# A change to a kernel

A Trainium2 kernel in raw Bass. Each change is traced through the code before it is run; then its result is given, and at the end why.

## The inputs

From the reference program:

~~~python
D_MODEL = 1024
BATCH = 1
SEQ = 1024
DEPTH = 2
N_MIXERS = 3
POOL_WINDOWS = (2, 4, 8, 16)
POOL_GROUPS = len(POOL_WINDOWS)
POOL_GROUP_DIM = D_MODEL // POOL_GROUPS
SGU_CHUNK = 128
SGU_WIDTH = D_MODEL
SGU_HEAD_DIM = 128
SGU_HEADS = SGU_WIDTH // SGU_HEAD_DIM
MLA_HEADS = 16
MLA_Q_LORA = 256
MLA_KV_LORA = 128
MLA_NOPE = 128
MLA_ROPE = 64
MLA_V = 128
ROPE_THETA = 10000.0
Q_BLOCK = 128
D_FF = 4 * D_MODEL
RMS_EPS = 1e-6
LN_EPS = 1e-5
MAX_POS_OFFSET = 4096
N_POOL_LAYERS = len(range(0, DEPTH, N_MIXERS))
N_SGU_LAYERS = len(range(1, DEPTH, N_MIXERS))
N_MLA_LAYERS = len(range(2, DEPTH, N_MIXERS))
DEPTH_2 = 1
GRID_W = 64
HEAD_DIM = 64
D_MIX = D_MODEL
A_HEADS = 8
A_KV_HEADS = 2
B_HEADS = 8
A_WIDTH = A_HEADS * HEAD_DIM
A_KV_WIDTH = A_KV_HEADS * HEAD_DIM
B_WIDTH = B_HEADS * HEAD_DIM
SPLITS = (A_WIDTH, A_KV_WIDTH, A_KV_WIDTH, A_WIDTH, B_WIDTH, B_WIDTH, B_WIDTH, B_WIDTH)
D_IN = sum(SPLITS)
AXIS_DIM = HEAD_DIM // 2
ROPE_PAIRS = AXIS_DIM // 2
def setup_inputs(seed=0):
    out = dict(first_inputs(seed))
    for name, value in second_inputs(seed + 1).items():
        if name != "x":
            out[name + "_2"] = value
    return out
def setup_inputs(seed=0):
    import zlib
    import numpy as np
    out = dict(_drawn_inputs(seed))
    spreads = {}
    factors = {'sgu_ln_g': 4.222,
     'sgu_ln_b': 8.0,
     'sgu_b_s': 2.808,
     'norm_gain_2': 8.0,
     'q_norm_a_2': 8.0,
     'k_norm_a_2': 8.0,
     'na_rpb_2': 35.89,
     'final_norm_gain_2': 7.776}
    for name, (base, spread) in spreads.items():
        noise = np.random.default_rng([zlib.crc32(name.encode()), seed]).standard_normal(out[name].shape)
        drawn = base * np.exp(spread * noise) if base else spread * noise
        out[name] = __import__('jax').numpy.asarray(drawn.astype(out[name].dtype))
    for name, factor in factors.items():
        out[name] = (out[name] * factor).astype(out[name].dtype)
    return out
~~~

## The kernel

This version passes the check below. Parts that the changes do not touch are left out, as marked.

~~~python
import concourse.bass as bass
import numpy as np
from concourse import mybir
F32 = mybir.dt.float32
F32R = mybir.dt.float32r
ALU = mybir.AluOpType
ACT = mybir.ActivationFunctionType
AX_X = mybir.AxisListType.X
P = 128
S = 1024
D = 1024
KT = D // P
NH = 2
H = S // NH
F = 4 * D
UC = 256
UNIT = KT * UC
CHUNKS = F // UC
FT = UC // P
MODS = 6 * KT
STAGES = 4
A_BANKS, D_BANKS = 2, 4
WINDOWS = (2, 4, 8, 16)
HD = 64
QT = S // P
GRID = 64
# ... lines 27 to 62 left out
    def add(self, **more):
        for name, k in more.items():
            self.n[name] += k
# ... lines 66 to 85 left out
def reach(eng, sem, count):
    if not isinstance(count, int) or count > 0:
        eng.wait_ge(sem, count)
def build(nc, x_in, cols_in, const_in, ada_w, pool_w, sgu_in, sgu_ws, sgu_bs, sgu_out, w1, w2,
          rope_in, mask_in, w_in2, rpb, w_out2, out):
    top = [(nc.sbuf_base + 31) // 32 * 32]
    def sb(name, shape, dt=F32, at=None):
        size = 4 * int(np.prod(shape[1:]))
        where = top[0] if at is None else at
        if at is None:
            top[0] += (size + 31) // 32 * 32
        assert where + size <= nc.sbuf_usable_end, name
        return nc.alloc_sbuf_tensor_at(name, shape, dt, offset=where)
    cols = sb("cols", [P, NCOLS])
    const = sb("const", [P, NCONST])
    ones = sb("ones", [P, P])
    epsc = sb("epsc", [P, 3])
    root = sb("root", [P, 1])
    c_act = sb("c_act", [P, KT])
    mod = sb("mod", [P, 2, MODS])
    gain = sb("gain", [P, 5, KT])
    pg = sb("pg", [P, KT])
    std = sb("std", [P, 4])
    std1 = sb("std1", [P, NH, 4])
# ... lines 110 to 113 left out
    X = sb("X", [P, KT, S])
    h_at = top[0]
    Hhi = sb("Hhi", [P, KT, S], F32R)
    Hlo = sb("Hlo", [P, KT, S], F32R)
    m_at = top[0]
    Mhi = sb("Mhi", [P, 2, FT, S], F32R)
    Mlo = sb("Mlo", [P, 2, FT, S], F32R)
    Whi = sb("Whi", [P, 2, UNIT], F32R)
    Wlo = sb("Wlo", [P, 2, UNIT], F32R)
    stage = sb("stage", [P, STAGES, UNIT])
    t_at = top[0]
# ... lines 125 to 129 left out
    acc_at = top[0] = t_at + 16 * S
    acc = sb("acc", [P, D])
    SUM2 = sb("SUM2", [P, H], at=m_at)
    Vhi = sb("Vhi", [P, 2, KT, P], F32R, at=t_at)
    Vlo = sb("Vlo", [P, 2, KT, P], F32R, at=t_at + 4 * 2 * S)
    ws = sb("ws", [P, KT, P], at=acc_at)
    bs = sb("bs", [P, KT, P])
    WShi = sb("WShi", [P, 2, P], F32R)
    WSlo = sb("WSlo", [P, 2, P], F32R)
    V = sb("V", [P, KT, D], at=m_at)
    bstat = sb("bstat", [P, KT, 2, 6], at=t_at)
# ... lines 141 to 159 stand in the diff
    QX = nc.dram_tensor("q_heads", (2, 16, HD, S), F32).ap()
    KX = nc.dram_tensor("k_heads", (2, 12, HD, S), F32).ap()
    VX = nc.dram_tensor("v_heads", (12, S, 2, HD), F32).ap()
    NF, NI = 14 * GRID, 9 * GRID
    BX = nc.dram_tensor("position_bias", (8, P, NF + NI), F32).ap()
    OH = sb("OH", [P, SLOTS, H], F32R, at=m_at)
    OL = sb("OL", [P, SLOTS, H], F32R, at=m_at + 4 * SLOTS * H)
    TA3 = sb("TA3", [P, 3, H], at=x_at + 20 * S)
    rope = sb("rope", [P, 2, S], at=acc_at)
# ... lines 169 to 183 left out
    PE_ = sb("probs", [P, 2, S], at=t_at)
# ... lines 185 to 193 left out
    PS_ALL = nc.alloc_psum_tensor("banks", [P, 8, H], F32)
    A, Dn, B6, B7 = PS_ALL[:, 0:2, :], PS_ALL[:, 2:6, :], PS_ALL[:, 6, :], PS_ALL[:, 7, :]
    SB_, TP, OB = PS_ALL[:, 0:4, :], PS_ALL[:, 4:6, :], PS_ALL[:, 6:8, :]
    def col(name):
        a, b = COLS[name]
        return cols[:, a:b]
    def con(name):
        a, b = CONST[name]
        return const[:, a:b]
    def half(hf):
        return slice(hf * H, (hf + 1) * H)
    def stats(hf):
        return (B6, A[:, 1, :])[hf]
    def pair_of(hf, v):
        return stats(hf)[:, 0:8].rearrange("p (t v) -> p v t", v=2)[:, v, :]
# ... lines 209 to 212 left out
    def adds(order, i):
        return sum(1 <= tile(order, n)[1] < KT - 1 for n in range(i + 1))
    def complete(order, hf):
# ... lines 216 to 225 stand in the diff
    cols_loaded, const_loaded = sem("cols_loaded"), sem("const_loaded")
    x_loaded = [sem(f"x_loaded{k}") for k in range(KT)]
    stage_in = [sem(f"stage_filled{i}") for i in range(STAGES)]
    unit_done = sem("unit_done")
    w_hi = sem("weight_hi")
    a_ready, a_free = sem("a_ready"), sem("a_free")
    d_ready, d_free = sem("d_ready"), sem("d_free")
    tb_ready = sem("tb_ready")
    ta_ready = sem("ta_ready")
    hi_done, lo_done = sem("hi_done"), sem("lo_done")
    sq_done, sum_done, stat_done = sem("square_done"), sem("sum_done"), sem("stat_done")
    g_sq_ready = sem("g_sq_ready")
    std_ready, both_ready, std1_ready = sem("std_ready"), sem("both_ready"), sem("std1_ready")
    x_rescaled = sem("x_rescaled")
    r1_own, r1_ready = sem("r1_own"), sem("r1_ready")
# ... lines 241 to 250 stand in the diff
    ws_loaded, ws_masked, bs_ready = sem("ws_loaded"), sem("ws_masked"), sem("bs_ready")
    x_stored, x_back, x_back_first = sem("x_stored"), sem("x_back"), sem("x_back_first")
    bs_own, row_sum = sem("bs_own"), sem("row_sum")
# ... lines 254 to 272 left out
    po_ready, out_done = sem("pooled_ready"), sem("out_done")
    def src_in(w, c):
        return w.rearrange("(k p) n -> p k n", p=P)[:, :, bass.ds(c * UC, UC)]
    def src_w2(l, c):
        return w2[l].rearrange("(q p) n -> p q n", p=P)[:, bass.ds(c * FT, FT), :]
    def src_ada(l, cc, q):
        return ada_w[l].rearrange("(k p) n -> p k n", p=P)[:, 2 * q:2 * q + 2, bass.ds(cc * D, D)]
# ... lines 280 to 297 left out
    def walk(eng, parts):
        do = {**dict.fromkeys(STEPS, nothing), **parts}
        T = Tally()
        def ada(l, cc, q):
            do["ada"](T, l, cc, q)
            T.add(u=1, ada=1)
        def mods(l, cc):
            do["mods"](T, l, cc)
            T.add(mod=1)
        def split(src, kind=None):
# ... lines 308 to 332 left out
        def count_norm(dual=False):
            T.add(q=2 * KT, s=0 if dual else 12, st=2 * KT if dual else 4, n=2)
        do["start"](T)
# ... lines 336 to 342 stand in the diff
                step("up", nxt, A4, par, first)
            def down(par, nxt, ahead=4):
                step("down", nxt, D16, mod[:, l, 5 * KT:6 * KT], par, ahead)
            def passes(first, count, with_ada):
                def body(i):
                    for half_pass in range(2):
                        c = 2 * (i + first) + half_pass
                        if with_ada:
                            ada(1, i, 2 * half_pass)
# ... lines 352 to 377 left out
        T.add(sp=1)
# ... lines 379 to 396 left out
        T.add(h=2 * KT)
# ... lines 398 to 405 left out
        T.add(sp=1)
        norm(4)
        ahead = [src_in(w_in2, c) for c in range(1, 13)] + [src_in(w_out2, c) for c in range(4)] + [LOADED] * 2
        for T.lead in range(2):
            do["ahead"](T, ahead[T.lead])
        T.lead = 2
# ... lines 412 to 416 left out
        T.add(c=-1)
        do["v_a"](T)
        T.add(a=2)
        do["vals"](T, 0, P, P)
        stores("vals", 0, P, P)
        T.add(c=1, d=8, o=8, ol=8)
# ... lines 423 to 443 left out
        T.add(h=2 * KT)
# ... lines 445 to 448 left out
        T.add(x=2 * KT)
# ... lines 450 to 452 left out
    def load_head(eng, T, kind, i, e, what, ahead=0):
# ... lines 454 to 470 left out
        if what == "q":
            src = QX[:, bass.ds(head, 1), :, :].rearrange("s h p n -> s (h p) n")
        else:
            src = KX["kh kl".split().index(what), bass.ds(kv, 1), :, :].broadcast_to([2, HD, S])
        for s in range(2):
            eng.dma_start(buffer[s * HD:(s + 1) * HD, e, :].bitcast(F32), src[s]).then_inc(qk_loaded[e], 16)
# ... lines 477 to 479 left out
    with block:
        @block.sync
        def _(sync):
            def load(T, src):
                if src is LOADED:
                    return
                s = (T.n["u"] + T.lead) % STAGES
                reach(sync, unit_done, T("u", 1 - STAGES + T.lead))
                sync.dma_start(stage[:, s, :].rearrange("p (a n) -> p a n", a=src.shape[1]),
                               src).then_inc(stage_in[s], 16)
            def start(T):
                sync.dma_start(cols[:], cols_in).then_inc(cols_loaded, 16)
            def opening(T):
                for k in range(KT):
# ... lines 494 to 506 stand in the diff
            def spill(T):
                if T("sp") == 1:
                    sync.wait_ge(x_back_first, 16 * FT)
                    sync.wait_ge(x_back, 16 * (KT - FT))
                for k in range(KT):
                    sync.wait_ge(d_free, T("d", KT + k + 1 - 16))
                    sync.dma_start(x_saved[k * P:(k + 1) * P, :], X[:, k, :]).then_inc(x_stored, 16)
            def spatial(T):
                sync.wait_ge(unit_done, T("u"))
                sync.wait_ge(mod_done, T("mod"))
# ... lines 517 to 519 left out
            def resplit(T):
                sync.wait_ge(x_stored, 16 * KT * T("sp"))
                for k in range(KT):
                    sync.wait_ge(lo_done, T("h", KT + k + 1))
                    sync.dma_start(X[:, k, :], x_saved[k * P:(k + 1) * P, :]).then_inc(x_back_first if k < FT else x_back, 16)
            def store(T, i, n_dma, lo, pairs):
# ... lines 526 to 528 left out
                for dst, src in pairs:
                    sync.dma_start(dst, src).then_inc(slot_stored[(T.n["o"] + i) % SLOTS], 16)
# ... lines 531 to 583 left out
            def position_bias(h):
                for par in range(2):
                    for row, n, at in ((1 - par, 14, 0), (3 - par, 9, NF)):
                        src = bass.AP(rpb.tensor, (h * 15 + row) * 127 + 63, [[127, n], [-1, GRID], [1, GRID]])
# ... lines 588 to 597 left out
            def finish(T):
                sync.wait_ge(d_free, T("d"))
                for hf in range(NH):
                    for k in range(KT):
                        reach(sync, x_scaled, T("x", KT * hf + k + 1 - 16))
                        sync.dma_start(out[k * P:(k + 1) * P, half(hf)], X[:, k, half(hf)]).then_inc(out_done, 16)
                sync.wait_ge(out_done, 16 * KT * NH)
# ... lines 605 to 609 left out
        def _(pool):
            def start(T):
                nc.gpsimd.memset(ones[:], 1.0).then_inc(set_ready, 1)
                nc.gpsimd.memset(epsc[:, 0:1], EPS).then_inc(set_ready, 1)
                nc.gpsimd.memset(epsc[:, 1:2], LN_EPS).then_inc(set_ready, 1)
                nc.gpsimd.memset(epsc[:, 2:3], EPS * EPS).then_inc(set_ready, 1)
                nc.gpsimd.memset(PH[:, :, 0:PAD], 0.0).then_inc(set_ready, 1)
                nc.gpsimd.memset(PS[:, :, 0:PAD], 0.0).then_inc(set_ready, 1)
                pool.wait_ge(set_ready, 6)
# ... lines 619 to 622 left out
            def add_squares(T, order, i):
# ... lines 624 to 627 left out
                pool.wait_ge(sq_done, T("q", i + 1))
# ... lines 629 to 635 left out
            def constant_term():
                pool.wait_ge(const_loaded, 16)
                pool.wait_ge(own_window, 4)
                nc.gpsimd.tensor_tensor(window[:], window[:], con("invc")[:, 15:64:16], ALU.mult).then_inc(own_window, 1)
                pool.wait_ge(own_window, 5)
                nc.gpsimd.tensor_tensor(window[:], window[:], ones[:, 0:4], ALU.subtract).then_inc(own_window, 1)
                pool.wait_ge(own_window, 6)
                pool.wait_ge(mod_done, 1)
                nc.gpsimd.tensor_tensor(shift[:].rearrange("p (g d) -> p g d", d=2),
# ... lines 645 to 693 stand in the diff
            def down(T, gate, par, ahead, then=None):
                if then not in (None, 4):
                    for i in range(2 * KT):
# ... lines 697 to 700 left out
            def heads(T, what, j, nf):
                if T.n["r"] == 0:
                    pool.wait_ge(lo_done, T("h"))
# ... lines 704 to 711 left out
            def spatial(T):
                pool.wait_ge(ws_loaded, 32)
                for h in range(KT):
                    nc.gpsimd.tensor_tensor(ws[:, h, :], ws[:, h, :], con("tri"), ALU.mult).then_inc(ws_masked, 1)
            def scale(T, u, kind):
                pool.wait_ge(rd_done, T("v", u + 1))
                pool.sem_inc(sums_seen, 1)
                row = PE_[:, u % 2, 0:width(kind, u)]
# ... lines 720 to 778 left out
        def _(act):
            def start(T):
                act.wait_ge(cols_loaded, 16)
                nc.scalar.activation(c_act[:], col("c"), ACT.Silu).then_inc(c_ready, 1)
            def split(T, src):
# ... lines 784 to 787 left out
                nc.scalar.activation(Whi[:, T.n["w"] % 2, :], stage[:, s, :], ACT.Copy).then_inc(w_hi, 1)
            def square(T, order, i, dual=False, flip=0):
# ... lines 790 to 801 left out
                nc.scalar.activation(SQ[:, i % 2, :], X[:, k ^ flip, half(hf)], ACT.Square).then_inc(sq_done, 1)
            def deviation(T, order, hf, dual=False):
                act.wait_ge(set_ready, 6)
                act.wait_ge(stat_done, T("st", complete(order, hf) if dual else 2 * hf + 2))
                reach(act, rstd_own, T("n", hf))
                if dual:
                    nc.scalar.activation(std1[:, hf, :], pair_of(hf, 0), ACT.Sqrt, scale=1.0 / D,
                                         bias=epsc[:, 0:1]).then_inc(std1_ready, 1)
                    act.wait_ge(both_ready, hf + 1)
                source = both[:] if dual else stats(hf)[:, 0:4]
                nc.scalar.activation(std[:], source, ACT.Sqrt, scale=1.0 / D,
                                     bias=epsc[:, 2:3] if dual else epsc[:, 0:1]).then_inc(std_ready, 1)
            def norm_hi(T, which, n):
                hf, k = n // KT, n % KT
                shift = 0.0 if which == 4 else mod[:, which // 2, (which % 2) * 3 * KT + k:(which % 2) * 3 * KT + k + 1]
                act.wait_ge(tb_ready, T("b", n + 1))
                nc.scalar.activation(Hhi[:, k, half(hf)], NB[:, n % 4, :], ACT.Identity, bias=shift).then_inc(hi_done, 1)
            def completed(T, order, i, at, then):
                act.wait_ge(d_free, at)
                square(T, order, i, then == 4, 6 if then == 1 else 0)
                if order == "down":
                    if i == 10:
                        deviation(T, order, 0, then == 4)
# ... lines 825 to 843 stand in the diff
                act.wait_ge(row_ready, cc + 1)
                act.wait_ge(unit_done, 4 * cc + 4)
                for h in range(2):
                    nc.scalar.activation((rows[0:1, cc, half(h)] if cc < 2 else row2[0:1, 0, half(h)]),
                                         row_bank(cc, h), ACT.Copy).then_inc(row_copied, 1)
# ... lines 849 to 877 stand in the diff
                for i in range(4 * j, 4 * j + 4):
                    completed(T, "project", i, i + 1, 1)
            def norm(T, which, order):
# ... lines 881 to 891 left out
            def project(T, j, gate, first, then=None):
                if j == 0 and then is not None:
                    act.wait_ge(set_ready, 6)
# ... lines 895 to 898 left out
            def up(T, par, first):
                for hf in range(NH):
                    for f in range(FT):
                        i = hf * FT + f
                        act.wait_ge(a_ready, T("a", i + 1))
                        if first and i == 0:
                            act.wait_ge(lo_done, T("h"))
                        reach(act, ta_ready, T("t", i - 1))
                        nc.scalar.activation(TB[:, i % 2, :], A[:, i % 2, :], ACT.Relu).then_inc(a_free, 1)
                        act.wait_ge(a_free, T("a", i + 1))
                        act.wait_ge(lo_done, T("h", i - 1))
                        nc.scalar.activation(TA[:, i % 2, :], TB[:, i % 2, :], ACT.Square).then_inc(ta_ready, 1)
                        act.wait_ge(ta_ready, T("t", i + 1))
                        nc.scalar.activation(Mhi[:, par, f, half(hf)], TA[:, i % 2, :], ACT.Copy).then_inc(hi_done, 1)
            def values(T, j):
                for i in range(KT):
                    act.wait_ge(a_ready, T("a", i + 1))
                    nc.scalar.activation(V[:, i, j * UC:(j + 1) * UC], A[:, i % 2, 0:UC], ACT.Gelu).then_inc(a_free, 1)
# ... lines 917 to 978 left out
            def plain(T, what, head):
                for i in range(4):
                    slot = slot_for(T, i)
                    act.wait_ge(d_ready, T("d", i + 1))
                    nc.scalar.activation(OH[:, slot, :], Dn[:, i, :], ACT.Copy,
                                         scale=HD ** -0.5 if what == "q" else 1.0).then_inc(out_hi, 1)
# ... lines 985 to 1007 left out
            def probs_hi(T, u, kind):
                for g, first, m in banks(width(kind, u)):
# ... lines 1010 to 1012 left out
                    nc.scalar.activation(probs_t(PTh, u, kind, first, m), TP[:, g, 0:m * P]
                                         .rearrange("p (k q) -> p k q", q=P), ACT.Copy).then_inc(th_done, 1)
            def lower_half(T, g):
                act.wait_ge(o_ready, T("vg", g + 1))
                reach(act, os_done, T("vg", g - 1))
                nc.scalar.activation(OT[0:HD, g % 2, :], OB[HD:P, g % 2, :], ACT.Copy).then_inc(ot_done, 1)
# ... lines 1019 to 1039 left out
        def _(dve):
# ... lines 1041 to 1043 left out
                instruction.then_inc(dve_own, 1)
                dve.wait_ge(dve_own, own[0])
            def start(T):
                dve.wait_ge(c_ready, 1)
# ... lines 1048 to 1054 stand in the diff
                if q == 0:
                    nc.vector.tensor_scalar(out=acc[:], in0=stage[:, s, 0:D], scalar1=c_act[:, 0:1], scalar2=None,
                                            op0=ALU.mult).then_inc(ada_half, 1)
                else:
                    nc.vector.scalar_tensor_tensor(out=acc[:], in0=stage[:, s, 0:D], scalar=c_act[:, 2 * q:2 * q + 1],
                                                   in1=acc[:], op0=ALU.mult, op1=ALU.add).then_inc(ada_half, 1)
                dve.wait_ge(ada_half, T("ada", 1))
                nc.vector.scalar_tensor_tensor(out=acc[:], in0=stage[:, s, D:2 * D],
                                               scalar=c_act[:, 2 * q + 1:2 * q + 2], in1=acc[:], op0=ALU.mult,
                                               op1=ALU.add).then_inc(unit_done, 1)
# ... lines 1065 to 1071 stand in the diff
                if first == 0:
                    dve.wait_ge(w_hi, T("w", 1 + w - T.n["w"]))
                at = slice(first * UNIT // 2, after * UNIT // 2)
                ins = nc.vector.tensor_tensor(Wlo[:, w % 2, at], stage[:, u % STAGES, at],
                                              Whi[:, w % 2, at].bitcast(F32), ALU.subtract)
                if after == 2:
                    ins.then_inc(unit_done, 1)
            def make_gain(T, which):
                if which == 4:
# ... lines 1081 to 1084 left out
                    nc.vector.tensor_tensor(gain[:, 4, :], col("final_g"), col("gain2"), ALU.mult).then_inc(gain_ready, 1)
                    return
                l, sc = which // 2, (which % 2) * 3 * KT + KT
                dve.wait_ge(mod_done, T("mod"))
# ... lines 1089 to 1091 left out
            def invert(T, hf, dual=False):
# ... lines 1093 to 1102 left out
                dve.wait_ge(std_ready, T("n", hf + 1))
                reach(dve, rstd_ready, T("n", hf))
                nc.vector.reciprocal(rstd[:], std[:]).then_inc(rstd_own, 1)
            def opening(T):
# ... lines 1107 to 1122 stand in the diff
                dve.wait_ge(set_ready, 6)
                dve.wait_ge(tb_ready, 2 * n + 2)
                for j in range(group + 1):
                    chained(nc.vector.tensor_tensor(PS[:, j % 2, PAD:], last[:, PAD:],
                                                    last[:, PAD - reach_back:PAD + S - reach_back], ALU.add))
                    last, reach_back = PS[:, j % 2, :], 2 * reach_back
                chained(nc.vector.scalar_tensor_tensor(out=PO[:, k, :], in0=last[:, PAD:],
                                                       scalar=1.0 / WINDOWS[group], in1=PH[:, n % 2, PAD:],
                                                       op0=ALU.mult, op1=ALU.subtract))
                chained(nc.vector.tensor_tensor(PF[:], last[:, PAD:PAD + 16],
                                                con("invc")[:, group * 16:(group + 1) * 16], ALU.mult))
                nc.vector.tensor_tensor(PO[:, k, 0:16], PF[:], PH[:, n % 2, PAD:PAD + 16],
                                        ALU.subtract).then_inc(po_ready, 1)
            def first_mods(count, *columns):
# ... lines 1137 to 1168 stand in the diff
                    dve.wait_ge(d_ready, i + 1)
                    nc.vector.scalar_tensor_tensor(out=X[:, k, half(hf)], in0=Dn[:, i % D_BANKS, :],
                                                   scalar=pg[:, k:k + 1], in1=X[:, k, half(hf)],
                                                   op0=ALU.mult, op1=ALU.add).then_inc(d_free, 1)
            def split_lo(T, i, out_lo, out_hi):
                dve.wait_ge(hi_done, T("h", i + 1))
                nc.vector.tensor_tensor(out_lo, TA[:, i % 2, :], out_hi.bitcast(F32),
                                        ALU.subtract).then_inc(lo_done, 1)
            def norm_scaled(T, which, n):
# ... lines 1178 to 1182 left out
                nc.vector.scalar_tensor_tensor(out=NB[:, n % 4, :], in0=X[:, k, half(hf)],
                                               scalar=gain[:, which, k:k + 1], in1=(B7, Dn[:, 0, :])[hf],
                                               op0=ALU.mult, op1=ALU.mult).then_inc(tb_ready, 1)
            def norm_lo(T, which, n):
                hf, k = n // KT, n % KT
                shift = 0.0 if which == 4 else mod[:, which // 2, (which % 2) * 3 * KT + k:(which % 2) * 3 * KT + k + 1]
                dve.wait_ge(hi_done, T("h", n + 1))
                nc.vector.scalar_tensor_tensor(out=Hlo[:, k, half(hf)], in0=NB[:, n % 4, :], scalar=shift,
                                               in1=Hhi[:, k, half(hf)].bitcast(F32), op0=ALU.add,
                                               op1=ALU.subtract).then_inc(lo_done, 1)
# ... lines 1193 to 1233 left out
            def spatial(T):
                dve.wait_ge(ws_loaded, 32)
                dve.wait_ge(row_sum, 1)
                for h in range(KT):
                    bank = (B6, B7)[h // 4]
# ... lines 1239 to 1264 left out
            def mix(T, j):
                for h in range(2):
                    head = 2 * j + h
                    for hf in range(NH):
# ... lines 1269 to 1272 left out
                        bank = Dn[:, i % D_BANKS, :]
# ... lines 1274 to 1374 left out
            def row_maxima(T, u, kind, n):
# ... lines 1376 to 1379 left out
                else:
# ... lines 1381 to 1387 left out
                    bank = SB_[:, 2 * (u % 2):2 * (u % 2) + 2, :].rearrange("p b n -> p (b n)")[:, 0:n]
# ... lines 1389 to 1451 left out
        def _(pe):
            def product(out_bank, hi_lo_w, hi_lo_x, start, stop):
                (whi, wlo), (xhi, xlo) = hi_lo_w, hi_lo_x
                nc.tensor.matmul(out_bank, whi, xhi, start=start, stop=False)
                nc.tensor.matmul(out_bank, whi, xlo, start=False, stop=False)
                return nc.tensor.matmul(out_bank, wlo, xhi, start=False, stop=stop)
            def weights(T, at):
                c = T.n["c"] % 2
                return Whi[:, c, at:at + P], Wlo[:, c, at:at + P]
            def start(T):
                pe.wait_ge(set_ready, 6)
            def ada(T, l, cc, q):
                pass
# ... lines 1465 to 1471 stand in the diff
                ins.then_inc(ada_sum, 1)
            def stat(T, hf, squares, start, stop, weights=None):
                rhs = ones[:, 0:1] if weights is None else weights
                n = rhs.shape[-1]
                for t in range(4):
                    ins = nc.tensor.matmul(stats(hf)[:, n * t:n * t + n], squares[:, t * P:(t + 1) * P], rhs,
# ... lines 1478 to 1482 left out
            def eighth(T, order, hf):
                i = complete(order, hf) - 1
                pe.wait_ge(sq_done, T("q", i + 1))
                stat(T, hf, SQ[:, i % 2, :], False, True)
            def both_stats(T, i):
                hf, k = tile("down", i)
                pe.wait_ge(sq_done, T("q", i + 1))
                pe.wait_ge(g_sq_ready, 2)
                stat(T, hf, SQ[:, i % 2, :], k == 0, k == KT - 1, g_sq[:, k, :])
            def spread(T, hf, bank):
                pe.wait_ge(rstd_own, T("n", hf + 1))
                if T.n["n"] == 0:
                    pe.wait_ge(const_loaded, 16)
                along_columns(bank).then_inc(rstd_ready, 1)
# ... lines 1497 to 1514 left out
            def ada_rows(u):
                cc, q = u // 4, u % 4
                if u == 0:
                    pe.wait_ge(c_ready, 1)
                if u == 8:
                    pe.wait_ge(x_std, 2)
                pe.wait_ge(stage_in[u % STAGES], 16 * (u // STAGES + 1))
                for k in range(2):
                    for h in range(2):
                        ins = nc.tensor.matmul(row_bank(cc, h), c_act[:, 2 * q + k:2 * q + k + 1],
                                               stage[:, u % STAGES, k * D + h * H:k * D + (h + 1) * H],
                                               start=q + k == 0, stop=q + k == 4)
                        if q == 3 and k == 1 and h == 0:
# ... lines 1528 to 1554 stand in the diff
                    both_stats(T, 15)
                else:
                    first_seven(T, order, 1)
                    eighth(T, order, 1)
                if order == "project":
                    pe.wait_ge(tb_ready, T("b"))
                    spread(T, 0, B7)
                spread(T, 1, Dn[:, 0, :])
            def pool_group(T, j):
                g = 3 - j
                for i in range(4):
# ... lines 1566 to 1594 stand in the diff
                    for f in range(FT):
                        i = hf * FT + f
                        reach(pe, a_free, T("a", i - A_BANKS + 1))
                        for k in range(KT):
                            if first and f == 0:
                                pe.wait_ge(lo_done, T("h", hf * KT + k + 1 - 2 * KT))
                            ins = product(A[:, i % A_BANKS, :], weights(T, k * UC + f * P),
                                          (Hhi[:, k, half(hf)], Hlo[:, k, half(hf)]), k == 0, k == KT - 1)
                        ins.then_inc(a_ready, 1)
            def down(T, gate, par, ahead, then=None):
                pe.wait_ge(unit_done, T("uc"))
                for hf in range(NH):
                    for k in range(KT):
                        i = hf * KT + k
                        reach(pe, d_free, T("d", i - D_BANKS + 1))
                        for f in range(FT):
                            if i == 0:
                                pe.wait_ge(lo_done, T("h", -ahead))
# ... lines 1613 to 1617 left out
            def spatial(T):
                pe.wait_ge(ws_masked, KT)
                pe.wait_ge(tb_ready, T("b"))
# ... lines 1621 to 1623 left out
            def values(T, j):
                pe.wait_ge(unit_done, T("uc"))
                c = T.n["c"] % 2
                for i in range(KT):
                    reach(pe, a_free, T("a", i - A_BANKS + 1))
                    for k in range(KT):
                        if j == 0:
                            pe.wait_ge(lo_done, T("h", KT * (i // 4) + k + 1 - 2 * KT))
# ... lines 1632 to 1713 left out
                        ins = nc.tensor.matmul(B6[:, t * P:(t + 1) * P], HX[:, t, :], con("ident"),
                                               start=True, stop=True)
# ... lines 1716 to 1730 left out
            def vals(T, head, at, n):
                pe.wait_ge(unit_done, T("uc"))
                c = T.n["c"] % 2
                for i in range(QT):
# ... lines 1735 to 1742 left out
                    tok, bank = slice(i * P, (i + 1) * P), Dn[:, i % D_BANKS, 0:n]
# ... lines 1744 to 1749 left out
            def scores(T, u, kind, n, before):
# ... lines 1751 to 1758 left out
                for at in range(0, n, H):
                    m = min(H, n - at)
                    bank = SB_[:, 2 * (u % 2) + at // H, 0:m]
# ... lines 1762 to 1772 left out
                        ins = nc.tensor.transpose(TP[:, g, k * P:(k + 1) * P], PE_[:, u % 2, a:a + P], con("ident"))
# ... lines 1774 to 1813 left out
def constants():
    ident = np.eye(P, dtype=np.float32)
# ... lines 1816 to 1826 left out
def rope_tables():
    t = np.arange(S)
    inv = np.float32(10000.0) ** (-np.arange(16, dtype=np.float32) * np.float32(2.0 / 32))
    row = (t // GRID).astype(np.float32)[:, None] * inv
# ... lines 1831 to 1876 left out
~~~

## The check

Each version is built for the chip and then run in the instruction-level simulator with its race detector on. The run must end, and the outputs must be finite and agree with the reference within bounds. A version can fail by a data race, a semaphore race, a deadlock, NaN or inf, wrong values, a read of memory that it has not written, or a refusal by the build. The simulator fills memory that was never written with NaN and refuses most reads of bytes that still belong to an earlier tile.

## Change 1, to the kernel above

~~~diff
--- before.py
+++ after.py
@@ -141,19 +141,16 @@
     mv = sb("mv", [P, KT, 2])
     vstd = sb("vstd", [P, KT])
     vrs = sb("vrs", [P, KT])
-    PW = sb("PW", [P, UNIT], at=acc_at)
+    PW = sb("PW", [P, UNIT], at=m_at + 32 * S)
     PO = sb("PO", [P, KT, S], at=h_at + 4 * KT * S)
-    XSQ = sb("XSQ", [P, 2, S], at=t_at)
+    XSQ = sb("XSQ", [P, 4, S], at=t_at)
     PAD = 16
     PH = sb("PH", [P, 2, PAD + S], at=m_at + 4 * H)
     PS = sb("PS", [P, 2, PAD + S], at=m_at + 4 * H + 8 * (PAD + S))
-    PG = sb("PG", [P, 2, S], at=m_at + 4 * H + 16 * (PAD + S))
+    PG = sb("PG", [P, KT, S], at=h_at)
     PF = sb("PF", [P, 16], at=m_at + 4 * H + 24 * (PAD + S) )
-    RS = sb("RS", [P, 2, H], at=m_at + 27200)
-    C3 = sb("C3", [P, KT, D], at=h_at)
     w_at = m_at + 32 * S
     rows = sb("rows", [1, 2, D], at=w_at + 4 * UNIT)
-    acc3 = sb("acc3", [P, D], at=w_at + 12 * UNIT)
     row2 = sb("row2", [1, 1, D], at=w_at + 12 * UNIT + 4 * D)
     window = sb("window", [P, 4])
     shift = sb("shift", [P, KT])
@@ -216,10 +213,10 @@
         return KT * (hf + 1) if order == "down" else 14 + 2 * hf
     def pooled_tile(n):
         return KT - 2 - n // 2 * 2 + n % 2
-    def pool_columns(cc):
-        return A[:, cc == 2, cc * KT:cc * KT + KT]
+    def mod_columns(cc):
+        return Dn[:, 0, cc * KT:cc * KT + KT] if cc < 2 else A[:, 0, cc * KT:cc * KT + KT]
     def row_bank(cc, h):
-        return PS_ALL[0:1, (2 + 2 * cc if cc < 2 else 6) + h, :]
+        return PS_ALL[0:1, (2, 4, 0)[cc] + h, :]
     def half_of(r):
         return r % 4 // 2 if r < 8 else r - 8
     sem = nc.alloc_semaphore
@@ -241,10 +238,10 @@
     rstd_own, rstd_ready = sem("rstd_own"), sem("rstd_ready")
     x_sum, x_std, x_rstd = sem("x_sum"), sem("x_std"), sem("x_rstd")
     row_ready, row_copied = sem("row_ready"), sem("row_copied")
-    c3_loaded, c3_scaled, c3_added = sem("c3_loaded"), sem("c3_scaled"), sem("c3_added")
+    x_paired, x_spread = sem("x_paired"), sem("x_spread")
     own_window, shift_ready = sem("own_window"), sem("shift_ready")
-    pooled_g, po_tail = sem("pooled_scaled"), sem("pooled_tail")
-    pool_w_loaded, pool_w_split = sem("pool_w_loaded"), sem("pool_w_split")
+    pooled_g = sem("pooled_scaled")
+    pool_w_loaded = sem("pool_w_loaded")
     ada_half, ada_sum, mod_done = sem("ada_half"), sem("ada_sum"), sem("mod_done")
     dve_own, c_ready, set_ready = sem("dve_own"), sem("c_ready"), sem("set_ready")
     gain_ready = sem("gain_ready")
@@ -336,7 +333,7 @@
         do["opening"](T)
         T.add(q=KT)
         do["pool"](T)
-        T.add(u=17, ada=4, mod=3, w=2, c=1, b=16, h=KT, g=1, d=16)
+        T.add(u=21, ada=8, mod=4, w=2, c=1, b=16, g=1, d=16)
         T.n["un"] = T.n["u"]
         def mlp(l, ada_passes):
             def up(par, nxt, first=False):
@@ -494,13 +491,10 @@
                     sync.dma_start(X[:, k, :], x_in[k * P:(k + 1) * P, :]).then_inc(x_loaded[k], 16)
                 sync.dma_start(const[:], const_in).then_inc(const_loaded, 16)
             def pool(T):
-                for u in range(17):
-                    if u == 4:
-                        for q in range(4):
-                            sync.dma_start(C3[:, 2 * q:2 * q + 2, :], src_ada(0, 3, q)).then_inc(c3_loaded, 16)
+                for u in range(21):
                     if u == 8:
                         sync.dma_start(PW[:].rearrange("p (a n) -> p a n", a=KT), src_pool).then_inc(pool_w_loaded, 16)
-                    src = src_in(w1[0], 0) if u == 12 else src_ada(0, u // 4 if u < 12 else 4, (u - u // 13) % 4)
+                    src = src_in(w1[0], 0) if u == 12 else src_ada(0, (u - u // 13) // 4, (u - u // 13) % 4)
                     reach(sync, unit_done, u + 1 - STAGES)
                     sync.dma_start(stage[:, u % STAGES, :].rearrange("p (a n) -> p a n", a=src.shape[1]),
                                    src).then_inc(stage_in[u % STAGES], 16)
@@ -645,49 +639,15 @@
                                         mod[:, 0, 0:KT].rearrange("p (g d) -> p g d", d=2),
                                         window[:].rearrange("p (g d) -> p g d", d=1).broadcast_to([P, 4, 2]),
                                         ALU.mult).then_inc(shift_ready, 1)
-            def pool_weights_lo():
-                pool.wait_ge(pool_w_loaded, 16)
-                pool.wait_ge(w_hi, 1)
-                nc.gpsimd.tensor_tensor(Wlo[:, 0, :], PW[:], Whi[:, 0, :].bitcast(F32),
-                                        ALU.subtract).then_inc(pool_w_split, 1)
-            def first_weights_lo():
-                pool.wait_ge(unit_done, 12)
-                pool.wait_ge(w_hi, 2)
-                nc.gpsimd.tensor_tensor(Wlo[:, 1, :], stage[:, 12 % STAGES, :], Whi[:, 1, :].bitcast(F32),
-                                        ALU.subtract).then_inc(unit_done, 1)
-            def pooled_lo(n):
-                k = pooled_tile(n)
-                pool.wait_ge(hi_done, n + 1)
-                nc.gpsimd.tensor_tensor(Hlo[:, k, :], PG[:, n % 2, :], Hhi[:, k, :].bitcast(F32),
-                                        ALU.subtract).then_inc(lo_done, 1)
-            def pool_pairs(n):
-                k = pooled_tile(n)
-                x = PH[:, n % 2]
-                pool.wait_ge(tb_ready, 2 * n + 2)
-                nc.gpsimd.tensor_tensor(PO[:, k, 1:S], x[:, PAD:PAD + S - 1], x[:, PAD + 1:PAD + S],
-                                        ALU.subtract).then_inc(po_tail, 1)
-                nc.gpsimd.tensor_tensor(PO[:, k, 0:1], x[:, PAD:PAD + 1], x[:, PAD:PAD + 1],
-                                        ALU.subtract).then_inc(po_ready, 1)
             def opening(T):
-                for k in range(1, KT):
-                    pool.wait_ge(c3_scaled, k + 1)
-                    reach(pool, c3_added, k - 1)
-                    nc.gpsimd.tensor_tensor(acc3[:], C3[:, 0, :] if k == 1 else acc3[:], C3[:, k, :],
-                                            ALU.add).then_inc(c3_added, 1)
+                for m in range(4):
+                    pool.wait_ge(sq_done, 2 * m + 2)
+                    at = 2 * m % 4
+                    nc.gpsimd.tensor_tensor(XSQ[:, at, :], XSQ[:, at, :], XSQ[:, at + 1, :], ALU.add).then_inc(x_paired, 1)
             def pool_step(T):
                 constant_term()
-                pool_weights_lo()
-                for n in range(6):
-                    pooled_lo(n)
-                pool_pairs(6)
-                squares_of(T, 0)
-                pool_pairs(7)
-                pooled_lo(6)
-                squares_of(T, 1)
-                pooled_lo(7)
-                first_weights_lo()
-                squares_of(T, 2)
-                squares_of(T, 3)
+                for j in range(4):
+                    squares_of(T, j)
             def squares_of(T, j):
                 for i in range(4 * j, 4 * j + 4):
                     add_squares(T, "project", i)
@@ -825,19 +785,17 @@
                     if i >= 14:
                         norm_hi(T, then, i - 14)
             def opening(T):
+                act.wait_ge(set_ready, 6)
+                nc.scalar.activation(root[:], epsc[:, 0:1], ACT.Sqrt)
                 for k in range(KT):
                     act.wait_ge(x_loaded[k], 16)
-                    reach(act, x_sum, 2 * k - 2)
-                    nc.scalar.activation(XSQ[:, k % 2, :], X[:, k, :], ACT.Square).then_inc(sq_done, 1)
-                act.wait_ge(set_ready, 6)
+                    if k >= 4:
+                        act.wait_ge(x_sum, 2 * (k // 2) - 2)
+                    nc.scalar.activation(XSQ[:, k % 4, :], X[:, k, :], ACT.Square).then_inc(sq_done, 1)
                 for hf in range(NH):
-                    act.wait_ge(x_sum, 2 * KT - 1 + hf)
-                    nc.scalar.activation(RS[:, hf, :], (B7, B6)[hf], ACT.Sqrt, scale=1.0 / D,
+                    act.wait_ge(x_sum, 7 + hf)
+                    nc.scalar.activation(std1[:, hf, :], stats(hf)[:, 0:4], ACT.Sqrt, scale=1.0 / D,
                                          bias=epsc[:, 0:1]).then_inc(x_std, 1)
-                act.wait_ge(c3_loaded, 16 * 4)
-                for k in range(KT):
-                    nc.scalar.activation(C3[:, k, :], C3[:, k, :], ACT.Copy,
-                                         scale=c_act[:, k:k + 1]).then_inc(c3_scaled, 1)
                 copy_row(0)
                 copy_row(1)
             def copy_row(cc):
@@ -849,29 +807,23 @@
             def scaled(n):
                 k = pooled_tile(n)
                 act.wait_ge(po_ready, n + 1)
-                reach(act, po_tail, n - 5)
-                reach(act, lo_done, n - 1)
-                nc.scalar.activation(PG[:, n % 2, :], PO[:, k, :], ACT.Identity, scale=gain[:, 0, k:k + 1],
+                nc.scalar.activation(PG[:, k, :], PO[:, k, :], ACT.Identity, scale=gain[:, 0, k:k + 1],
                                      bias=shift[:, k:k + 1]).then_inc(pooled_g, 1)
-                act.wait_ge(pooled_g, n + 1)
-                nc.scalar.activation(Hhi[:, k, :], PG[:, n % 2, :], ACT.Copy).then_inc(hi_done, 1)
             def pool(T):
-                act.wait_ge(pool_w_loaded, 16)
-                nc.scalar.activation(Whi[:, 0, :], PW[:], ACT.Copy).then_inc(w_hi, 1)
                 act.wait_ge(gain_ready, 1)
                 act.wait_ge(shift_ready, 1)
-                act.wait_ge(c3_added, KT - 1)
-                for n in range(6):
-                    if n == 4:
-                        copy_row(2)
+                for n in range(5):
+                    scaled(n)
+                copy_row(2)
+                for n in range(5, KT):
                     scaled(n)
                 squares_of(T, 0)
-                scaled(6)
-                squares_of(T, 1)
-                scaled(7)
                 act.wait_ge(stage_in[12 % STAGES], 16 * (12 // STAGES + 1))
                 act.wait_ge(mod_done, 2)
-                nc.scalar.activation(Whi[:, 1, :], stage[:, 12 % STAGES, :], ACT.Copy).then_inc(w_hi, 1)
+                for h in range(2):
+                    at = slice(h * UNIT // 2, (h + 1) * UNIT // 2)
+                    nc.scalar.activation(Whi[:, 1, at], stage[:, 12 % STAGES, at], ACT.Copy).then_inc(w_hi, 1)
+                squares_of(T, 1)
                 squares_of(T, 2)
                 squares_of(T, 3)
             def squares_of(T, j):
@@ -1048,7 +1000,6 @@
             def ada(T, l, cc, q):
                 s = T.n["u"] % STAGES
                 if q == 0:
-                    dve.wait_ge(pool_w_split, 1)
                     reach(dve, ada_sum, T("mod"))
                 dve.wait_ge(stage_in[s], T.fill() * 16)
                 reach(dve, unit_done, T("u"))
@@ -1065,7 +1016,7 @@
             def mods(T, l, cc):
                 dve.wait_ge(ada_sum, T("mod", 1))
                 b = COLS[f"ada_b{l}"][0]
-                sums_of = pool_columns(4) if T.n["mod"] == 2 else B6[:, 0:KT]
+                sums_of = mod_columns(cc) if T.n["mod"] in (2, 3) else B6[:, 0:KT]
                 nc.vector.tensor_tensor(mod[:, l, bass.ds(cc * KT, KT)], sums_of,
                                         cols[:, bass.ds(cc * KT + b, KT)], ALU.add).then_inc(mod_done, 1)
             def weights_lo(T, u, w, first, after):
@@ -1107,16 +1058,22 @@
                 dve.wait_ge(const_loaded, 16)
                 for hf in range(NH):
                     dve.wait_ge(x_std, hf + 1)
-                    nc.vector.reciprocal(RS[:, hf, :], RS[:, hf, :]).then_inc(x_rstd, 1)
+                    nc.vector.reciprocal(std1[:, hf, :], std1[:, hf, :]).then_inc(x_rstd, 1)
             def normed(n):
                 k = pooled_tile(n)
-                for hf in range(NH):
-                    dve.wait_ge(x_rstd, hf + 1)
+                for hf, bank in enumerate((B7, B6)):
+                    dve.wait_ge(x_spread, hf + 1)
                     if n >= 2:
                         reach(dve, po_ready, n - 1)
                     nc.vector.scalar_tensor_tensor(out=PH[:, n % 2, PAD + hf * H:PAD + (hf + 1) * H],
-                                                   in0=X[:, k, half(hf)], scalar=0.5 if k < 2 else 1.0, in1=RS[:, hf, :],
+                                                   in0=X[:, k, half(hf)], scalar=0.5 if k < 2 else 1.0, in1=bank,
                                                    op0=ALU.mult, op1=ALU.mult).then_inc(tb_ready, 1)
+            def pooled_pair(n):
+                k, x = pooled_tile(n), PH[:, n % 2]
+                dve.wait_ge(tb_ready, 2 * n + 2)
+                nc.vector.tensor_tensor(PO[:, k, 1:S], x[:, PAD:PAD + S - 1], x[:, PAD + 1:PAD + S], ALU.subtract)
+                nc.vector.tensor_tensor(PO[:, k, 0:1], x[:, PAD:PAD + 1], x[:, PAD:PAD + 1],
+                                        ALU.subtract).then_inc(po_ready, 1)
             def pooled(n):
                 k = pooled_tile(n)
                 group, last, reach_back = k // 2, PH[:, n % 2, :], 1
@@ -1137,32 +1094,41 @@
                 dve.wait_ge(ada_sum, count)
                 for cc in columns:
                     at = slice(cc * KT, (cc + 1) * KT)
-                    ins = nc.vector.tensor_tensor(mod[:, 0, at], pool_columns(cc), col("ada_b0")[:, at], ALU.add)
+                    ins = nc.vector.tensor_tensor(mod[:, 0, at], mod_columns(cc), col("ada_b0")[:, at], ALU.add)
                 ins.then_inc(mod_done, 1)
             def pool(T):
                 for n in range(6):
                     normed(n)
                     pooled(n)
                     if n == 2:
-                        first_mods(1, 0, 1, 3)
+                        first_mods(1, 0, 1)
                         T.add(mod=1)
                         make_gain(T, 0)
                         T.add(mod=-1)
-                normed(6)
-                normed(7)
+                for n in (6, 7):
+                    normed(n)
+                    pooled_pair(n)
                 first_mods(2, 2)
                 dve.wait_ge(mod_done, 2)
                 chained(nc.vector.tensor_tensor(pg[:], mod[:, 0, 2 * KT:3 * KT], col("pool_scale"), ALU.mult))
-                for j in range(3):
-                    add_pooled(j)
+                add_pooled(0)
+                dve.wait_ge(unit_done, 12)
+                dve.wait_ge(w_hi, 2)
+                nc.vector.tensor_tensor(Wlo[:, 1, :], stage[:, 12 % STAGES, :], Whi[:, 1, :].bitcast(F32),
+                                        ALU.subtract).then_inc(unit_done, 1)
+                add_pooled(1)
                 T.add(u=13, mod=2)
-                for q in range(4):
-                    ada(T, 0, 4, q)
-                    T.add(u=1, ada=1)
-                    if q == 1:
-                        add_pooled(3)
-                mods(T, 0, 4)
-                T.add(u=-17, ada=-4, mod=-2)
+                for cc in (3, 4):
+                    for q in range(4):
+                        ada(T, 0, cc, q)
+                        T.add(u=1, ada=1)
+                        if cc == 4 and q == 1:
+                            add_pooled(3)
+                    mods(T, 0, cc)
+                    T.add(mod=1)
+                    if cc == 3:
+                        add_pooled(2)
+                T.add(u=-21, ada=-8, mod=-4)
             def add_pooled(j):
                 for i in range(4 * j, 4 * j + 4):
                     hf, k = i % 4 // 2, KT - 2 - 2 * j + i % 2
@@ -1465,7 +1431,7 @@
             def mods(T, l, cc):
                 pe.wait_ge(unit_done, T("u"))
                 reach(pe, mod_done, T("mod"))
-                sums_of = pool_columns(4) if T.n["mod"] == 2 else B6[:, 0:KT]
+                sums_of = mod_columns(cc) if T.n["mod"] in (2, 3) else B6[:, 0:KT]
                 for j in range(KT):
                     ins = nc.tensor.matmul(sums_of[:, j:j + 1], acc[:, j * P:(j + 1) * P], ones[:, 0:1],
                                            start=True, stop=True)
@@ -1528,27 +1494,33 @@
                             ins.then_inc(row_ready, 1)
                 ins.then_inc(unit_done, 1)
             def turn_rows(cc):
-                pe.wait_ge(row_copied, 2 * cc + 2)
+                pe.wait_ge(row_copied, 4 if cc < 2 else 6)
                 row = rows[0:1, cc] if cc < 2 else row2[0:1, 0]
                 for j in range(KT):
-                    ins = nc.tensor.matmul(pool_columns(cc)[:, j:j + 1], row[:, j * P:(j + 1) * P], ones[0:1, 0:1],
+                    ins = nc.tensor.matmul(mod_columns(cc)[:, j:j + 1], row[:, j * P:(j + 1) * P], ones[0:1, 0:1],
                                            start=True, stop=True)
                 return ins
             def opening(T):
-                for k in range(KT):
-                    pe.wait_ge(sq_done, k + 1)
+                for m in range(4):
+                    pe.wait_ge(x_paired, m + 1)
                     for hf in range(NH):
-                        nc.tensor.matmul((B7, B6)[hf], ones[:], XSQ[:, k % 2, half(hf)], start=k == 0,
-                                         stop=k == KT - 1).then_inc(x_sum, 1)
-                for u in range(9):
+                        for t in range(4):
+                            at = hf * H + t * P
+                            ins = nc.tensor.matmul(stats(hf)[:, t:t + 1], XSQ[:, 2 * m % 4, at:at + P], ones[:, 0:1],
+                                                   start=m == t == 0, stop=m == t == 3)
+                        ins.then_inc(x_sum, 1)
+                ada_rows(0)
+                pe.wait_ge(const_loaded, 16)
+                for hf, bank in enumerate((B7, B6)):
+                    pe.wait_ge(x_rstd, hf + 1)
+                    for t in range(4):
+                        ins = nc.tensor.matmul(bank[:, t * P:(t + 1) * P], std1[:, hf, t:t + 1].broadcast_to([P, P]),
+                                               con("ident"), start=True, stop=True)
+                    ins.then_inc(x_spread, 1)
+                for u in range(1, 9):
                     ada_rows(u)
                 turn_rows(0)
-                turn_rows(1)
-                pe.wait_ge(c3_added, KT - 1)
-                for j in range(KT):
-                    ins = nc.tensor.matmul(pool_columns(3)[:, j:j + 1], acc3[:, j * P:(j + 1) * P], ones[:, 0:1],
-                                           start=True, stop=True)
-                ins.then_inc(ada_sum, 1)
+                turn_rows(1).then_inc(ada_sum, 1)
             def norm(T, which, order):
                 if which == 4:
                     both_stats(T, 14)
@@ -1566,29 +1538,33 @@
                     hf, d, n = i // 2, i % 2, 4 * j + i
                     reach(pe, d_free, n - D_BANKS + 1)
                     for kk in range(2):
-                        pe.wait_ge(lo_done, 2 * j + kk + 1)
-                        ins = product(Dn[:, i, :], weights(T, (2 * g + kk) * 2 * P + d * P),
-                                      (Hhi[:, 2 * g + kk, half(hf)], Hlo[:, 2 * g + kk, half(hf)]),
-                                      kk == 0, kk == 1)
+                        pe.wait_ge(pooled_g, 2 * j + kk + 1)
+                        w = (2 * g + kk) * 2 * P + d * P
+                        ins = nc.tensor.matmul(Dn[:, i, :], PW[:, w:w + P], PG[:, 2 * g + kk, half(hf)],
+                                               start=kk == 0, stop=kk == 1)
                     ins.then_inc(d_ready, 1)
                     if n == 14:
-                        pe.wait_ge(mod_done, 2)
+                        pe.wait_ge(tb_ready, 2 * KT)
                         first_seven(T, "project", 0)
                     if n == 15:
                         eighth(T, "project", 0)
             def pool(T):
                 ada_rows(9)
-                pe.wait_ge(pool_w_split, 1)
-                pe.wait_ge(row_copied, 4)
+                pe.wait_ge(pool_w_loaded, 16)
+                pe.wait_ge(mod_done, 1)
                 pool_group(T, 0)
                 ada_rows(10)
                 ada_rows(11)
                 turn_rows(2).then_inc(ada_sum, 1)
-                for j in range(1, 4):
-                    pool_group(T, j)
+                pool_group(T, 1)
+                pool_group(T, 2)
                 T.add(u=17, mod=2)
+                mods(T, 0, 3)
+                T.add(u=-17, mod=-2)
+                pool_group(T, 3)
+                T.add(u=21, mod=3)
                 mods(T, 0, 4)
-                T.add(u=-17, mod=-2)
+                T.add(u=-21, mod=-3)
             def up(T, par, first=False):
                 pe.wait_ge(unit_done, T("uc"))
                 for hf in range(NH):
~~~

### Trace

1. Hunks in order.
- Buffers: `PW` moves to `m_at + 32 * S`, `XSQ` gets 4 slots, `PG` becomes `[P, KT, S]` at `h_at`. `RS`, `C3` and `acc3` go.
- Banks: `pool_columns` becomes `mod_columns` (bank 2 for cc<2, else bank 0). `row_bank` uses banks 2/3, 4/5, 0/1.
- Semaphores: `x_paired` and `x_spread` are new. The c3 semaphores, `po_tail` and `pool_w_split` go.
- Tally: u=21, ada=8, mod=4, no h.
- Sync: 21 units, no C3 loads.
- GpSimd: pair sums, then `constant_term()` and squares only.
- ACT: 4-slot squares, sqrt into `std1`, one `PG` write per tile, `w_hi` from two halves.
- DVE: `normed` reads PSUM, adds `pooled_pair`, `Wlo[:,1]`, and ada for cc 3 and 4.
- PE: column statistics, spread to B7/B6, fp32 pool product, mods 3 and 4.

2. Bytes. `Mhi` and `Mlo` take 16·S each, so `m_at + 32*S` is `Whi[:,0]`. `PW` is 4·2048 = 8192 B, exactly that slot. `rows` starts at `w_at + 8192`, which is `Whi[:,1]`. `row2` lies in `Wlo[:,1]`. `PF` ends at m_at+27072, below `PW`. `PG` is 32·S, exactly `Hhi`; `PO` is `Hlo`. `XSQ` is 16·S and ends at `acc_at`. No live neighbours meet among the printed names; some of the other tiles at `t_at` are in lines left out.

3. `XSQ` rotation: can ACT overwrite a slot still being read? k=4,5 wait `x_sum` 2, k=6,7 wait 4. PE increments twice per m, and m=0 reads slot 0 after `x_paired` 1, which follows the GpSimd read of slots 0 and 1. For m=1, slots 2 and 3 are released at 4. GpSimd waits `sq_done` 2, 4, 6, 8. Closed by `act.wait_ge(x_sum, 2 * (k // 2) - 2)`.

4. Statistics. For t, output column t on partition i is the sum for token hf·H+t·P+i. `start=m == t == 0` is true once per bank. The Trainium skill's PSUM page states that the first flag clears the whole bank's bits and that later unflagged writes overwrite where clear, then add. So columns 1 to 3 begin correctly at m=0, t=1..3 and accumulate for m=1..3. B6 and bank 1 are separate. `x_sum` is 7 after m=3, hf=0 and 8 after hf=1, matching `7 + hf`. ACT reads bank 6 while PE may write bank 1: no collision.

5. Spread. DVE inverts `std1[:, hf, :]` after `x_std`; PE waits `x_rstd`. The product of a broadcast column with `ident` gives out[i,j] = std1[j], the per-token factor in every partition. Identity is guarded by `const_loaded`. Hf 0 goes to B7 and hf 1 to B6, after ACT has read B6 (`x_std` precedes `x_rstd`). `enumerate((B7, B6))` in `normed` agrees. Only one PSUM input enters that instruction, so it is legal.

6. Are B7/B6 overwritten while `normed` still needs them? The next printed B6 writer is `first_seven(T, "project", 0)` at n=14. It now waits `tb_ready` 16, and eight `normed` calls make 16 increments. Mods 3 and 4 use bank 0. Closed by `pe.wait_ge(tb_ready, 2 * KT)`.

7. Row banks. cc 0 and 1 fill banks 2–5; ACT copies them, and `turn_rows` waits `row_copied` 4 before overwriting bank 2. cc 2 fills banks 0/1 from u=8 after `x_std` 2, so ACT has read bank 1. `turn_rows(2)` writes bank 0 at 16:24 after `row_copied` 6. `pool_group(0)` overwrites bank 2 only after `mod_done` 1, when DVE has read the columns. `mods(0,3)` waits `mod_done` 2, `mods(0,4)` waits 3.

8. `rows` versus `Whi[:,1]`: ACT writes after `mod_done` 2, which follows `ada_sum` 2. `row2` versus `Wlo[:,1]`: DVE had waited `ada_sum` 2 in `first_mods(2, 2)`. The next `Whi[:,0]` split on ACT comes after `squares_of(T, 3)` with `d_free` 16, so `PW` has been read.

9. Unit counts. Sources: u=13 gives 12 → cc 3, q 0; u=16 → cc 3, q 3; u=17 → cc 4, q 0; u=20 → 19 → cc 4, q 3. `unit_done`: 12 from PE, 13 from DVE after waiting 12 and `w_hi` 2, then 14..21 from `ada`. PE waits 17 and 21. Slot 0 is refilled at u=16 after 13, when both readers of unit 12 are finished. `ada_sum` runs 1, 2, 3, 4; `acc` for cc 4 waits 3. `ada_half` reaches 8, matching `ada=8`.

10. `pooled_pair`: the first subtraction has no increment, and ACT waits only `po_ready`. Can ACT read `PO[:,k,1:S]` too soon? The Trainium skill's PSUM page states that the VectorE queue is strict FIFO, and its VectorE page says the next operation does not start until the pipe is empty, while warning that this is not a visibility fence for an unwaited read. Here the reader is ACT and waits for the later instruction's completion, not an adjacent unwaited consumer. The loop in `first_mods` likewise signals only its last instruction. `PO` ranges are disjoint. Inputs wait `tb_ready` 2n+2. PH slot reuse at n=6,7 waits `po_ready` 5 and 6. Values: 0.5·(x[t−1]−x[t]), zero at t=0. This stays a slight residue, not a failure.

11. Pool product. `pooled_tile` gives 6,7,4,5,2,3,0,1; group j needs tiles 2g, 2g+1, ready at `pooled_g` 2j+1, 2j+2. Both operands are fp32, N=512, one bank. `norm_hi` into `Hhi[:,0,half 0]` follows `d_free` 16, and that half of `PG` is last read for n=13.

12. Deadlock? ACT `copy_row(2)` after five tiles needs PE units 10 and 11, after group 0, which needs two tiles and `mod_done` 1 from DVE at n=2: free. DVE `first_mods(2, 2)` then gets `ada_sum` 2. Group 1 needs `d_free` up to 4. ACT gives `w_hi` 2 after squares 0, DVE then runs `add_pooled(1)`, so group 2 gets `d_free` up to 8. PE `mods(0,3)` follows; DVE `mods(0,3)` follows it, then `add_pooled(2)` frees group 3's first bank. At n=14 PE needs squares up to i=12, from `add_pooled(3)`, which needs units 17 and 18, loaded at `unit_done` 14 and 15. No cycle.

13. Dropping h=KT: pool code no longer touches `hi_done` or `lo_done`, so counts begin at 0 consistently. Lines 1178–1182 of `norm_scaled` are left out; nothing printed uses an absolute count there. Later mods have T.n mod ≥ 4 and return to B6 on both engines.

14. No fault is found on the printed lines. The riskiest new access is PSUM B7/B6 holding the spread factors until all eight tiles are normalised, closed by `pe.wait_ge(tb_ready, 2 * KT)`. Remaining doubt lies in the unsignalled first half of `pooled_pair` and in the left-out overlays. The forecast is a pass.

Verdict before the run: it passes the check (chance of passing: 84 in 100).

### Result

The version passed the check. It also gave the right result on a Trainium2 chip.

## Why change 1 passed

A near version deadlocked:

~~~text
DeadlockException: Deadlock detected!
simulate(): machine quiescent with 8 timeline(s) still parked — deadlock:
  Core 0: DVE waits for ACT, ACT waits for DVE.
  The program has branches, so an instruction said to be still to come may never run.
  Core 0: DVE is stuck at I-4925 (TensorTensor, kernel.py:1024): weight_hi (Sem115) is 2 and must be >= 3. ACT I-2196 (Activation, kernel.py:748) would add 1, but comes 12 instructions after I-2163, where ACT is stuck; 46 more instructions would add to it.
[cut]
~~~

From that version to this one:

~~~diff
--- before.py
+++ after.py
@@ -821,5 +821,7 @@
                 act.wait_ge(stage_in[12 % STAGES], 16 * (12 // STAGES + 1))
                 act.wait_ge(mod_done, 2)
-                nc.scalar.activation(Whi[:, 1, :], stage[:, 12 % STAGES, :], ACT.Copy).then_inc(w_hi, 1)
+                for h in range(2):
+                    at = slice(h * UNIT // 2, (h + 1) * UNIT // 2)
+                    nc.scalar.activation(Whi[:, 1, at], stage[:, 12 % STAGES, at], ACT.Copy).then_inc(w_hi, 1)
                 squares_of(T, 1)
                 squares_of(T, 2)
@@ -1112,5 +1114,5 @@
                 add_pooled(0)
                 dve.wait_ge(unit_done, 12)
-                dve.wait_ge(w_hi, 1)
+                dve.wait_ge(w_hi, 2)
                 nc.vector.tensor_tensor(Wlo[:, 1, :], stage[:, 12 % STAGES, :], Whi[:, 1, :].bitcast(F32),
                                         ALU.subtract).then_inc(unit_done, 1)
~~~

The count that the near version broke is `w_hi`. The tally line keeps `w=2` for the pool stage. Before the change two ACT copies paid for it: `PW` into `Whi[:, 0, :]`, then unit 12 into `Whi[:, 1, :]`. The change deletes the first. The loop `for h in range(2)` copies unit 12 in halves and increments twice, so `w_hi` is still 2, and `dve.wait_ge(w_hi, 2)` waits for both halves before `Wlo[:, 1, :]`.

The next split has w = 2. `weights_lo` waits `T("w", 1 + w - T.n["w"])`, which is 3 in all, and `split` on ACT adds one: 2 + 1 = 3.

The near version copied unit 12 once and waited for 1. After the next split the count was only 2, which is the message: `weight_hi` "is 2 and must be >= 3". Counted from the hunk headers, line 1024 of the near version is the subtraction in `weights_lo`, and line 748 is the copy in ACT's `split`. ACT waited for DVE in turn, before the further splits that would have added to the count.

The deciding rule comes from the code: increments actually issued must equal what the tally adds. The message confirms it.

The trace in hindsight. Steps 1, 9 and 12 decided the relevant part: they have `w_hi` at 2 before DVE makes `Wlo[:,1]`, with two half copies feeding it. The trace did not compare that 2 with `w=2` in the tally or carry it to the next split's wait for 3; steps 9 and 13 make such a comparison for `ada`, `h` and `mod`, but not for `w`. Its named riskiest point, B7/B6, is really closed by `pe.wait_ge(tb_ready, 2 * KT)`, since 8 × 2 = 16.

Step 2 left the overlays in left-out lines open, and step 12's figure i=12 rests on `first_seven`, also left out. The simulator pass settles these doubts for the simulator. For step 10's unsignalled half, the chip run gave the right result, which is not a guarantee of order.

To carry over. When a change removes an instruction that increments a semaphore counted by a running tally, recount the increments against the tally's constant and carry the total to the first later wait that uses it.
